# A change to a kernel

A Trainium2 kernel in raw Bass. Each change is traced through the code before it is run; then its result is given, and at the end why.

## The inputs

From the reference program:

~~~python
D_MODEL = 1024
BATCH = 1
SEQ = 512
DEPTH = 1
DEC_BATCH = 8
DEC_SEQ = 4
PAST_LEN = 2048
PAGE_SIZE = 128
HEAD_DIM = 64
HEADS_PER_GROUP = 8
DIL_GROUPS = ((128, 1), (512, 4), (2048, 16))
N_DIL = len(DIL_GROUPS)
N_ATTN_HEADS = N_DIL * HEADS_PER_GROUP
ATTN_WIDTH = N_ATTN_HEADS * HEAD_DIM
ATTN_OUT = HEADS_PER_GROUP * HEAD_DIM
ROT_DIM = HEAD_DIM // 4
ROPE_THETA = 500000.0
QUERY_BLOCK = 128
CONV_WIDTH = D_MODEL
CONV_K = 3
N_EXPERT_GROUPS = 4
EXPERTS_PER_GROUP = 4
TOP_K_IN_GROUP = 2
D_EXPERT = 512
RMS_EPS = 1e-6
IN_COLS = 3 * CONV_WIDTH + 3 * ATTN_WIDTH + 2 * D_MODEL
kernel_name = 'hybrid_conv_dilattn_hmoe_step'
~~~

The reference program's inputs, by name, type and shape:

~~~text
x_prompt: float32 [1, 512, 1024]
x_sample: float32 [8, 4, 1024]
cache_k1: float32 [1, 8, 128, 8, 64]
cache_v1: float32 [1, 8, 128, 8, 64]
cache_k2: float32 [1, 8, 512, 8, 64]
cache_v2: float32 [1, 8, 512, 8, 64]
cache_k3: float32 [1, 8, 2048, 8, 64]
cache_v3: float32 [1, 8, 2048, 8, 64]
state_conv: float32 [1, 8, 2, 1024]
c_prompt: float32 [1, 1024]
c_sample: float32 [8, 1024]
norm1_g: float32 [1, 1024]
norm2_g: float32 [1, 1024]
normf_g: float32 [1024]
w_ada: float32 [1, 1024, 6144]
b_ada: float32 [1, 6144]
w_in: float32 [1, 1024, 9728]
conv_w: float32 [1, 3, 1024]
w_conv_out: float32 [1, 1024, 1024]
w_attn_out: float32 [1, 512, 1024]
w_o: float32 [1, 1024, 1024]
w_rg: float32 [1, 1024, 4]
b_rg: float32 [1, 4]
w_re: float32 [1, 1024, 16]
b_re: float32 [1, 16]
w1: float32 [1, 4, 4, 1024, 512]
w3: float32 [1, 4, 4, 1024, 512]
w2: float32 [1, 4, 4, 512, 1024]
~~~

## The kernel

This version passes the check below. Parts that the changes do not touch are left out, as marked.

~~~python
from contextlib import ExitStack
import concourse.bass as bass
from concourse import mybir
F32 = mybir.dt.float32
F32R = mybir.dt.float32r
BF16 = mybir.dt.bfloat16
U16 = mybir.dt.uint16
I32 = mybir.dt.int32
ALU = mybir.AluOpType
ACT = mybir.ActivationFunctionType
AX = mybir.AxisListType
P = 128
D = 1024
KC = D // P
SEQ = 512
DEC_B, DEC_T = 8, 4
NS = DEC_B * DEC_T
NT = SEQ + NS
HALF = NT // 2
TILES = SEQ // P
# ... lines 21 to 23 left out
AC = HEADS * HD // P
WINDOWS = (128, 512, 2048)
SCALE = HD ** -0.5
EPS = 1e-6
NEG = -3.0e38
NE, DE = 16, 512
# ... lines 30 to 34 left out
TABLE = 32
# ... lines 36 to 43 left out
A0, C0 = B_P, B_P + A_P
D0 = C0 + C_P
# ... lines 46 to 54 stand in the diff
KEYS_P = SEQ + 2 * P
KEYS_S = 2 * SEQ + P + GROUPS * NS
ROT = 8
def _build(nc, x_prompt, x_sample, cache_k1, cache_v1, cache_k2, cache_v2, cache_k3, cache_v3,
# ... lines 59 to 70 left out
    class Region:
        def __init__(self, at):
            self.at = at
        def __call__(self, name, shape, dt=F32):
            n = 2 if dt in (BF16, U16) else 4
            for s in shape[1:]:
                n *= s
            t = nc.alloc_sbuf_tensor_at(name, shape, dt, offset=self.at)
            self.at += -(-n // 32) * 32
            assert self.at <= top, (name, self.at, top)
            return t
# ... lines 82 to 91 stand in the diff
    stat = keep("stat", [P, 8])
    rstd = keep("rstd", [P, 8])
# ... lines 94 to 102 stand in the diff
    wlo = keep("wlo", [P, RING, KC, P], F32R)
    c_region = keep.at
    QB = keep("QB", [P, GROUPS, AC, DEC_B, NS])
    kTn = keep("kTn", [P, GROUPS, AC, NS])
# ... lines 107 to 117 stand in the diff
    maskp = r("maskp", [P, TILES, KEYS_P], U16)
    qT = r("qT", [P, 2, GROUPS, NT])
    kT = r("kT", [P, 2, GROUPS, NT])
# ... lines 121 to 128 left out
    nb = r("nb", [P, 2])
# ... lines 130 to 183 left out
    toks = r("toks", [NS, 3, D])
    wr = r("wr", [P, KC, 20])
    tri = r("tri", [P, P])
    tri_b = r("tri_b", [P, P], BF16)
# ... lines 188 to 194 stand in the diff
    lgT = Region(sqj_at)("lgT", [20, 2, P])
    r = Region(h2_at)
    h2 = r("h2", [P, TILES + 1, D])
    lg_at = r.at
# ... lines 199 to 226 left out
    e2Lo = Region(e2_at)("e2Lo", [P, 2, FC, D], F32R)
    r = Region(h2_at)
    e2Hi = r("e2Hi", [P, FC, D], F32R)
    hidHi = r("hidHi", [P, FC, TS], F32R)
# ... lines 231 to 238 stand in the diff
    yb2 = r("yb2", [P, TILES + 1, D])
    junk3 = r("junk3", [P, D])
    psum = nc.alloc_psum_tensor("psum", [P, 8, 512], F32)
    BANK_S, BANK_PT, BANK_O, BANK_KV, BANK_MISC = 2, 4, 5, 6, 7
# ... lines 243 to 245 left out
    wada = w_ada[0].rearrange("(k p) n -> p k n", p=P)
# ... lines 247 to 253 left out
    w2_v = w2[0].rearrange("g e (k p) f -> (g e) p k f", p=P)
    xp_v = x_prompt[0].rearrange("(n b a) d -> a b n d", b=4, a=TILES)
# ... lines 256 to 261 stand in the diff
            g, kv = divmod(j, 3)
            col = COL_Q + GROUPS * AC * P * kv + AC * P * g + P * c
            return win[:, :, col:col + P]
        if m < C0:
            f, j = divmod(m - A0, 3)
            return win[:, :, D * j + P * f:D * j + P * f + P]
        assert m >= D0
        return wo[:, :, P * (m - D0):P * (m - D0) + P]
# ... lines 270 to 278 left out
    for g in (2, 1):
# ... lines 280 to 282 left out
        for b in range(DEC_B):
            for kv in range(1 if g == 2 else 2):
                for i in range(parts):
                    src = caches[g][kv][0, b, DEC_T + i * n:DEC_T + (i + 1) * n].rearrange("r h d -> (r h d)")
                    dst = sample_kv[g][kv][0, b, i * n:(i + 1) * n].rearrange("r h d -> (r h d)")
                    SHIFTS.append((dst.rearrange("(x y) -> x y", x=64), src.rearrange("(x y) -> x y", x=64)))
    for kv in range(2):
        src = caches[0][kv][0, :, DEC_T:].rearrange("b r h d -> b (r h d)")
        dst = sample_kv[0][kv][0, :, 0:WINDOWS[0] - DEC_T].rearrange("b r h d -> b (r h d)")
# ... lines 292 to 299 left out
        half, kv, j, g = kv_units[w]
# ... lines 301 to 319 left out
    with ExitStack() as ctx:
        def sem(name):
            return ctx.enter_context(nc.semaphore(name))
# ... lines 323 to 329 stand in the diff
        first_ev = sem("first_ev")
        ada_pe = sem("ada_pe")
        ada_ev = sem("ada_ev")
        mrow_done = sem("mrow_done")
        mT_pe = sem("mT_pe")
        sq_done = sem("sq_done")
        ms_done = sem("ms_done")
        sqrt_done = sem("sqrt_done")
# ... lines 338 to 344 stand in the diff
        dve_local = sem("dve_local")
        hi_done = sem("hi_done")
# ... lines 347 to 360 left out
        misc_ev = sem("misc_ev")
# ... lines 362 to 405 left out
        late_in = sem("late_in")
# ... lines 407 to 465 left out
        def misc_use(G, part):
            m = G // 2
# ... lines 468 to 475 stand in the diff
        def _(sp):
            sp.dma_start(ident[:, :], k_ident).then_inc(cst_in, 16)
            sp.dma_start(ctok[0:1, :], c_prompt).then_inc(cst_in, 16)
            sp.dma_start(ctok[1:9, :], c_sample).then_inc(cst_in, 16)
            sp.dma_start(rows[0:48, :], b_ada[0].rearrange("(c p) -> c p", p=P)).then_inc(cst_in, 16)
            sp.dma_start(rows[48:56, :], norm1_g[0].rearrange("(c p) -> c p", p=P)).then_inc(cst_in, 16)
# ... lines 482 to 511 stand in the diff
                else:
# ... lines 513 to 517 left out
                    sp.dma_start(zdst, zsrc.to_broadcast([TS, 2 * (n1 - n0), 512])).then_inc(xz_out, 16)
            for m in range(C0, C0 + RING):
                sp.wait_ge(lo_done, m - RING + 1)
                src, dst = branch_source(m - C0, slice(0, P))
                sp.dma_start(dst, src).then_inc(raw_in[m % RING], 16)
# ... lines 523 to 527 left out
            for w, (half, kv, j, g) in enumerate(kv_units):
# ... lines 529 to 535 left out
                src = cache_source(w)
                dst = kvr[:, w % RING, 0:kv_tiles(g) * 512]
                if g == 2:
                    dst = dst.rearrange("p (r n) -> p r n", n=512)
                sp.dma_start(dst, src).then_inc(kv_in[w % RING], 16)
            def shift_v3(b, j):
                n = (WINDOWS[2] - DEC_T) // 4
                src = cache_v3[0, b, DEC_T + j * n:DEC_T + (j + 1) * n].rearrange("b r h d -> (b r h d)")
                dst = v3_s[0, b, j * n:(j + 1) * n].rearrange("b r h d -> (b r h d)")
                sp.dma_start(dst.rearrange("(x y) -> x y", x=64), src.rearrange("(x y) -> x y", x=64))\
                    .then_inc(shift_out, 16)
            with sp.Fori(0, KC - 1) as f:
                for j in range(RING):
                    shift_v3(bass.ds(f, 1), j)
                    sp.wait_ge(lo_done, 4 * f + (C0 + j + 1))
                    src, dst = branch_source(j, bass.ds(f * P + P, P))
                    sp.dma_start(dst, src).then_inc(raw_in[j], 16)
            for m in range(D0, N_P):
                sp.wait_ge(lo_done, m - RING + 1)
                sp.dma_start(wraw[:, m % RING], piece_source(m)).then_inc(raw_in[m % RING], 16)
                if m == D0 + RING - 1:
                    sp.wait_ge(grp, 2 * D0)
                    sp.wait_ge(g_lo, 2 * KC)
                    for a in range(TILES):
                        for b in range(4):
                            sp.dma_start(x2[32 * b:32 * b + 32, a, :], xp_v[a, b]).then_inc(xr_in, 16)
                    sp.dma_start(x2[0:NS, TILES, :], xs_v).then_inc(xr_in, 16)
            sp.dma_start(tri[:, :], k_tri).then_inc(late_in, 16)
            sp.dma_start(cst[:, :], k_small).then_inc(late_in, 16)
            sp.dma_start(sel[:, :], k_sel).then_inc(late_in, 16)
            sp.dma_start(wr[:, :, 0:4], w_rg[0].rearrange("(k p) n -> p k n", p=P)).then_inc(late_in, 16)
            sp.dma_start(wr[:, :, 4:20], w_re[0].rearrange("(k p) n -> p k n", p=P)).then_inc(late_in, 16)
            sp.dma_start(br[:, 0:4], b_rg.to_broadcast([P, 4])).then_inc(late_in, 16)
            sp.dma_start(br[:, 4:20], b_re.to_broadcast([P, 16])).then_inc(late_in, 16)
            sp.dma_start(e1[:, 0], w1_v[0]).then_inc(e1_in[0], 16)
            sp.dma_start(e3[:, 0], w3_v[0]).then_inc(e3_in[0], 16)
            sp.dma_start(e1[:, 1], w1_v[1]).then_inc(e1_in[1], 16)
# ... lines 573 to 587 stand in the diff
            sp.wait_ge(h2_done, TILES + 1)
            sp.dma_start(tokt[:, 0, :], normf_g.rearrange("(a n) -> a n", a=1).to_broadcast([P, D])).then_inc(nf_in, 16)
# ... lines 590 to 593 left out
            with sp.Fori(1, pairs) as jp:
                for q in range(2):
                    e = sp.value_load(tab[0:1, bass.ds(2 * jp + q, 1)], min_val=0, max_val=NE - 1)
                    sp.wait_ge(a_pe, 2 * jp + (q - 1))
                    sp.dma_start(e1[:, q], w1_v[bass.ds(e, 1)].rearrange("e p k f -> (e p) k f")).then_inc(e1_in[q], 16)
                    sp.wait_ge(ab_pe, 2 * jp + (q + 1))
                    sp.dma_start(e3[:, q], w3_v[bass.ds(e, 1)].rearrange("e p k f -> (e p) k f")).then_inc(e3_in[q], 16)
# ... lines 601 to 619 left out
        def _(pe):
            pe.wait_ge(cst_in, 128)
            pe.transpose(psum[:, 0, 0:88], rows[:, :], ident[0:88, 0:88]).then_inc(first_T, 1)
            pe.wait_ge(silu_done, 1)
            for k in range(KC):
                mm = pe.transpose(psum[:, 1, 16 * k:16 * k + 9], ctok[:, P * k:P * k + P], ident[0:9, 0:9])
            mm.then_inc(first_T, 1)
# ... lines 627 to 667 stand in the diff
                mm.then_inc(grp, 1)
            def keys_values_T(G):
# ... lines 670 to 673 left out
                if kind(m) == "k":
# ... lines 675 to 677 left out
                    src = kT[:, c % 2, g, :]
                else:
# ... lines 680 to 682 left out
                    src = vf[:, :]
# ... lines 684 to 688 left out
                at = 0 if kind(m) == "k" else NS * g
# ... lines 690 to 740 left out
            for G in range(2 * C0):
                m, t = divmod(G, 2)
                if misc_use(G, 0):
# ... lines 744 to 762 stand in the diff
                mm = pe.transpose(psum[0:18, 6 + k // 4, P * (k % 4):P * (k % 4) + P], last2[:, k, :], ident[:, :])
# ... lines 764 to 838 left out
            with pe.Fori(0, KC) as f:
                for j in range(RING):
# ... lines 841 to 843 left out
                    xhi, xlo = ((ybHi, ybLo), (hHi, hLo), (oHi, oLo), (hHi, hLo))[j]
# ... lines 845 to 854 left out
            for m in range(D0, N_P):
# ... lines 856 to 861 left out
                if 1 <= f < 5:
# ... lines 863 to 865 left out
                    src, rows_n = (bcp, P) if f % 2 else (bcs, NS)
# ... lines 867 to 889 left out
            pe.wait_ge(late_in, 128)
# ... lines 891 to 902 left out
                    router_T(tt - 2)
# ... lines 904 to 915 stand in the diff
                for s in range(tt + 1):
                    kk = P if s < TILES else NS
                    pe.matmul(psum[0:n, 5, 16 * tt:16 * tt + 16], (ones_b if s < tt else tri_b)[0:kk, 0:n],
                              chosen[0:kk, s, :], start=(s == 0), stop=(s == tt))
            for s in range(TILES + 1):
                kk = P if s < TILES else NS
# ... lines 922 to 930 stand in the diff
                        mm = pe.matmul(psum[0:rows_n, banks[n], :], sel[:, cols], gate2[:, 512 * n:512 * n + 512],
# ... lines 932 to 935 left out
            pe.sem_inc(ab_pe, 2)
            pe.sem_inc(ye_pe, 4)
            pe.sem_inc(xgT_pe, 1)
# ... lines 939 to 946 left out
            with pe.Fori(0, pairs) as jp:
                for q in range(2):
# ... lines 949 to 962 left out
                    for n in range(2):
# ... lines 964 to 972 left out
                                               start=(part == 0 and fc == 0), stop=(part == 2 and fc == FC - 1))
# ... lines 974 to 979 stand in the diff
            act.wait_ge(x_in, 16 * (4 * TILES + 1))
            for tt in range(TILES + 1):
                n = P if tt < TILES else NS
                if tt:
                    act.wait_ge(sq_done, tt)
                act.activation(junk[0:n, :], xt[0:n, tt, :], ACT.Square,
                               accum_out=stat[0:n, tt:tt + 1]).then_inc(sq_done, 1)
            act.wait_ge(ms_done, 1)
            act.activation(rstd[:, :], stat[:, :], ACT.Sqrt).then_inc(sqrt_done, 1)
            act.wait_ge(rec_done, 1)
# ... lines 990 to 996 stand in the diff
                    act.wait_ge(grp, pe_groups)
# ... lines 998 to 1022 stand in the diff
                    if m + LEAD < C0:
                        split_hi_at(m + LEAD)
                    if 2 <= m < B_P + 2 and kind(m - 2) == "v":
# ... lines 1026 to 1031 left out
                        act.activation(Vt[:, c % 2, :, g, :], psum[:, BANK_KV, :].rearrange("p (a n) -> p a n", n=P),
                                       ACT.Copy).then_inc(vt_ev, 1)
# ... lines 1034 to 1052 left out
                if kind(m) in "qkvu":
                    act.wait_ge(grp, G + 1)
                    if kind(m) in "qk":
# ... lines 1056 to 1058 left out
                        dst = rb[:, t, :]
                    elif kind(m) == "v":
                        if m >= 3:
                            act.wait_ge(kn_pe, 2 * (m // 3))
                        dst = vf[:, HALF * t:HALF * t + HALF]
                    else:
# ... lines 1065 to 1067 left out
                        dst = u_sb[:, t, :]
# ... lines 1069 to 1118 left out
            for tt in range(TILES + 1):
# ... lines 1120 to 1123 left out
                src = psum[:, 2 * (tt % 2):2 * (tt % 2) + 2, :].rearrange("p b (k n) -> p (b k) n", n=P)
# ... lines 1125 to 1134 left out
            with act.Fori(0, pairs) as jp:
                for q in range(2):
# ... lines 1137 to 1150 left out
                    act.dma_start(y_rows[bass.ds((2 * jp + q) * TS, TS), :], yev[:, q, :]).then_inc(ye_out[q], 16)
            def first_choice(tt):
                n = P if tt < TILES else NS
                act.wait_ge(yg_in[tt], 32)
                act.activation(ya[0:n, tt], ya[0:n, tt], ACT.Copy, scale=cw[0:n, 0, tt:tt + 1]).then_inc(ya_done, 1)
            first_choice(0)
            for tt in range(TILES + 2):
                if tt:
# ... lines 1159 to 1163 left out
                    act.activation(junk3[0:n, :], x2[0:n, a, :], ACT.Square,
                                   accum_out=stat[0:n, a:a + 1]).then_inc(f_sq, 1)
                if tt < TILES:
                    first_choice(tt + 1)
# ... lines 1168 to 1174 stand in the diff
            local = [0]
            def own(ins):
                local[0] += 1
# ... lines 1178 to 1189 stand in the diff
            dve.wait_ge(first_ev, 3)
            def split_lo(slot, count):
# ... lines 1192 to 1251 stand in the diff
                g, kv = divmod(j, 3)
                R = 4 * (m // 3) + 2 * kv + t
# ... lines 1254 to 1258 left out
                dve.tensor_tensor((kT if kv else qT)[:, c % 2, g, HALF * t:HALF * t + HALF], t1[:, t, :],
                                  shb[:, t, :], ALU.add).then_inc(rope_done, 1)
# ... lines 1261 to 1291 left out
            for G in range(2 * C0):
# ... lines 1293 to 1314 left out
                if t == 0:
# ... lines 1316 to 1322 left out
                    if u:
# ... lines 1324 to 1331 left out
                        dve.tensor_tensor_reduce(out=pr[:, s], in0=score[:, 0:KEYS_P], in1=maskp[:, a].bitcast(BF16),
                                                 scale=1.0, scalar=NEG, op0=ALU.add, op1=ALU.max,
                                                 accum_out=nmx[:, s:s + 1]).then_inc(s_mx, 1)
                        dve.wait_ge(s_mx, n + 1)
                        dve.tensor_scalar(nb[:, s:s + 1], nmx[:, s:s + 1], -SCALE, None, ALU.mult).then_inc(s_nb, 1)
                else:
                    u = unit_at(step)
                    if u:
# ... lines 1340 to 1342 left out
                        dve.tensor_scalar(pr[:, s], pr[:, s], ri[:, s:s + 1], None, ALU.mult).then_inc(p_done, 1)
                    u = unit_at(step - 1)
                    if u:
                        dve.wait_ge(ptb_pe, u[0] + 1)
                        if u[0] >= 1:
# ... lines 1348 to 1363 stand in the diff
                    R = 4 * (m // 3) + 2 * (m % 3) + t
                    dve.wait_ge(bank_free[t], m + 1)
# ... lines 1366 to 1414 left out
            for half in range(2):
# ... lines 1416 to 1429 left out
                for hh in range(2):
                    part = slice(HD * hh, HD * hh + HD)
                    src = psum[part, 4, 0:P].rearrange("p (k j n) -> p k j n", k=AC, j=4)[:, :, :, 4 * hh:4 * hh + 4]
# ... lines 1433 to 1583 left out
            dve.sem_inc(slot_done, 1)
            shape = [1, TABLE, NE]
# ... lines 1586 to 1592 left out
            own(dve.tensor_tensor(eidf[:, 32:32 + more], ends[0:1, 4, NE - 1:NE].to_broadcast([1, more]),
                                  cst[0:1, 16:16 + more], ALU.is_gt))
            own(dve.tensor_reduce(eidf[:, 47:48], eidf[:, 32:32 + more], AX.X, ALU.add))
# ... lines 1596 to 1605 stand in the diff
            dve.wait_ge(rt_act, 2)
            own(dve.tensor_scalar(rs1[:, 1], rs1[:, 0], 1.0, None, ALU.add))
            own(dve.reciprocal(rs1[:, 2], rs1[:, 1]))
            own(dve.tensor_tensor(cw[:, 0], rs1[:, 6], rs1[:, 2], ALU.mult))
            own(dve.tensor_tensor(cw[:, 1], cw[:, 0], rs1[:, 0], ALU.mult))
            pairs = dve.value_load(tab[0:1, TABLE:TABLE + 1], min_val=NE // 2, max_val=MAX_PAIRS)
            dve.sem_inc(hid_done, 2)
            dve.sem_inc(ye_ev1, 1)
# ... lines 1614 to 1771 left out
def _constants():
# ... lines 1773 to 1799 left out
    for half in range(2):
# ... lines 1801 to 1806 left out
        own = (new // DEC_T)[None, :] == 4 * half + j[:, None]
# ... lines 1808 to 1810 left out
    small = np.zeros((P, 96), np.float32)
    small[:, 0:4] = [4, 3, 2, 1]
    small[:, 8:8 + COUNT_STEPS] = TS * np.arange(1, COUNT_STEPS + 1)
    small[:, 16:32] = 2 * np.arange(16)
    small[:, 32:32 + TABLE] = np.arange(TABLE) - NE
# ... lines 1816 to 1824 stand in the diff
    }
# ... lines 1826 to 1836 left out
    for i, shape in enumerate(_OUTS):
# ... lines 1838 to 1841 left out
~~~

## The check

Each version is built for the chip and then run in the instruction-level simulator with its race detector on. The run must end, and the outputs must be finite and agree with the reference within bounds. A version can fail by a data race, a semaphore race, a deadlock, NaN or inf, wrong values, a read of memory that it has not written, or a refusal by the build. The simulator fills memory that was never written with NaN and refuses most reads of bytes that still belong to an earlier tile. The race detector takes semaphore waits and drains, with what follows from them, as order. Queue order serves between TensorE's matmuls and transposes, except in the row-tile case below; on another engine it does not order a compute instruction's write after an earlier compute instruction's read, whatever the distance. It also counts as data races, when nothing orders them, two engines on one PSUM bank and 32-partition quadrant, reads included; two matmuls from different row tiles of one tiling mode into one bank and quadrant; and two Pool instructions in which different Q7 cores both read or both write the same 16 partitions, the cores being counted from each operand's start partition. A wait on an engine's compute instruction covers its earlier compute instructions. Most reads of SBUF or PSUM bytes last written under another tensor's name are refused, padding included.

## Change 1, to the kernel above

~~~diff
--- before.py
+++ after.py
@@ -46,9 +46,11 @@
 N_P = D0 + D_P
 RING = 4
 LEAD = 3
-ADA_FIRST = 2 * KC
-ADA_MID = 5 * KC
-ADA_ALL = 6 * KC
+BLOCK = 512
+ADA_FIRST = (0, 2, 1, 3)
+ADA_MID = (4, 5, 6, 7, 8, 9)
+ADA_LAST = (10, 11)
+ADA_AT = {5 * i + 3: nb for i, nb in enumerate(ADA_MID)}
 SLOTS_B = 2 * 9
 STEPS = 9
 UNITS = 2 * TILES
@@ -82,10 +84,11 @@
     keep = Region(base)
     ident = keep("ident", [P, P])
     small = keep("small", [P, 96])
-    cT = keep("cT", [P, KC, 9])
+    fold = keep("fold", [P, 32])
+    cT = keep("cT", [P, KC, 32])
     stT = keep("stT", [P, KC, 2 * DEC_B])
-    modT = keep("modT", [P, ADA_MID, 9])
-    mrow = keep("mrow", [9, 2, 2 * P])
+    modT = keep("modT", [P, 5 * KC, 9])
+    mrow = keep("mrow", [P, BLOCK])
     A1 = keep("A1", [P, KC, 9])
     A2 = keep("A2", [P, KC, 9])
     last2 = keep("last2", [P, KC, 2 + 2 * DEC_B])
@@ -94,9 +97,10 @@
     oT_at = keep.at
     oT = keep("oT", [P, AC, NT])
     yb_at = keep.at
-    adar = Region(yb_at)("adar", [P, RING, KC, P])
+    adar = Region(yb_at)("adar", [P, RING, 2, BLOCK])
     yb = keep("yb", [P, KC, NT])
     hHi = keep("hHi", [P, KC, NT], F32R)
+    hraw = Region(keep.at)("hraw", [P, KC, NT])
     hLo = keep("hLo", [P, KC, NT], F32R)
     wraw = keep("wraw", [P, RING, KC, P])
     whi = keep("whi", [P, RING, KC, P], F32R)
@@ -107,11 +111,12 @@
     Vn = keep("Vn", [GROUPS * NS, AC, P])
     r = Region(keep.at)
     xt = r("xt", [P, TILES + 1, D])
-    hraw = r("hraw", [P, 2, KC, P])
     junk = r("junk", [P, D])
     ctok = r("ctok", [9, D])
     sttok = r("sttok", [2 * DEC_B, D])
     rows = r("rows", [88, P])
+    adarB = r("adarB", [P, RING, 2, BLOCK])
+    xT = r("xT", [P, KC, NT])
     r = Region(keep.at)
     ropec = r("ropec", [P, NT])
     ropes = r("ropes", [P, NT])
@@ -188,7 +193,7 @@
     ones_b = r("ones_b", [P, P], BF16)
     br = r("br", [P, 20])
     cst = r("cst", [P, 96])
-    sel = r("sel", [9, P + NS])
+    sel = r("sel", [P, P + NS])
     sqp = r("sqp", [P, TILES + 1, KC])
     sqj_at = r.at
     sqj = r("sqj", [P, TILES + 1, P], BF16)
@@ -231,8 +236,8 @@
     assert r.at <= lg_at
     r = Region(h2T_at)
     h2T = r("h2T", [P, 2, KC, P])
-    gate2 = r("gate2", [9, D])
-    adar2 = r("adar2", [P, RING, KC, P])
+    gate2 = r("gate2", [P, D])
+    adar2 = r("adar2", [P, RING, 2, BLOCK])
     assert r.at <= x2_at
     r = Region(oT_at)
     ya = r("ya", [P, TILES + 1, D])
@@ -256,6 +261,8 @@
     yp_v = y_prompt[0].rearrange("(n b a) d -> a b n d", b=4, a=TILES)
     xs_v = x_sample.rearrange("b q d -> (b q) d")
     ys_v = y_sample.rearrange("b q d -> (b q) d")
+    def ada_source(nb, j):
+        return wada[:, 2 * j:2 * j + 2, BLOCK * nb:BLOCK * nb + BLOCK]
     def piece_source(m):
         if m < A0:
             c, j = divmod(m, 9)
@@ -323,7 +330,10 @@
         cst_in = sem("cst_in")
         x_in = sem("x_in")
         rope_in = sem("rope_in")
-        ada_in = [sem(f"ada_in{k}") for k in range(RING)]
+        ada_in = [sem("ada_in0"), sem("ada_in1")]
+        a1_done = sem("a1_done")
+        xT_ev = [sem("xT_ev0"), sem("xT_ev1")]
+        hsam_done = sem("hsam_done")
         raw_in = [sem(f"raw_in{k}") for k in range(RING)]
         silu_done = sem("silu_done")
         first_T = sem("first_T")
@@ -338,7 +348,6 @@
         xn_done = sem("xn_done")
         xT_pe = sem("xT_pe")
         rec_done = sem("rec_done")
-        hraw_act = sem("hraw_act")
         hraw_done = sem("hraw_done")
         hhi_done = sem("hhi_done")
         hlo_done = sem("hlo_done")
@@ -468,8 +477,8 @@
             if part == 0:
                 return G % 2 == 0 and 2 <= m < B_P + 2 and kind(m - 2) in "kv"
             if part == 1:
-                return G % 2 == 1 and m < ADA_MID - ADA_FIRST
-            return G % 2 == 0 and 1 <= m <= ADA_MID - ADA_FIRST
+                return G % 2 == 1 and m in ADA_AT
+            return G % 2 == 0 and m - 1 in ADA_AT
         MISC = {(G, q): misc_before(G, q) for G in range(2 * C0) for q in range(3) if misc_use(G, q)}
         MISC_ALL = len(MISC)
         @block.sync
@@ -482,30 +491,30 @@
             sp.dma_start(rows[56:64, :], norm2_g[0].rearrange("(c p) -> c p", p=P)).then_inc(cst_in, 16)
             sp.dma_start(rows[64:88, :], conv_w[0].rearrange("j (c p) -> (j c) p", p=P)).then_inc(cst_in, 16)
             sp.dma_start(sttok[:, :], state_conv[0].rearrange("b r d -> (b r) d")).then_inc(cst_in, 16)
-            for k in range(RING):
-                sp.dma_start(adar[:, k], wada[:, :, P * k:P * k + P]).then_inc(ada_in[k], 16)
-            for a in range(TILES):
-                for b in range(4):
-                    sp.dma_start(xt[32 * b:32 * b + 32, a, :], xp_v[a, b]).then_inc(x_in, 16)
-            sp.dma_start(xt[0:NS, TILES, :], xs_v).then_inc(x_in, 16)
-            with sp.Fori(1, ADA_FIRST // RING) as i:
-                for k in range(RING):
-                    sp.wait_ge(ada_pe, 4 * i + (k - 3))
-                    sp.dma_start(adar[:, k], wada[:, :, bass.ds((4 * i + k) * P, P)]).then_inc(ada_in[k], 16)
+            for i, nb in enumerate(ADA_FIRST):
+                if i == 2:
+                    for m in range(RING):
+                        sp.dma_start(wraw[:, m], piece_source(m)).then_inc(raw_in[m], 16)
+                if i >= 2:
+                    sp.wait_ge(ada_pe, i - 1)
+                for j in range(RING):
+                    sp.dma_start((adar, adarB)[i % 2][:, j], ada_source(nb, j))\
+                        .then_inc(ada_in[i % 2], 16)
             for m in range(C0):
                 if m == RING:
-                    sp.wait_ge(hlo_done, TILES + 1)
+                    sp.wait_ge(hlo_done, KC)
                     sp.wait_ge(first_ev, 3)
                     sp.dma_start(ropec[:, :], k_ropec).then_inc(rope_in, 16)
                     sp.dma_start(ropes[:, :], k_ropes).then_inc(rope_in, 16)
                     sp.dma_start(maskp[:, :, :], k_maskp).then_inc(rope_in, 16)
                 if m >= RING:
                     sp.wait_ge(lo_done, m - RING + 1)
-                sp.dma_start(wraw[:, m % RING], piece_source(m)).then_inc(raw_in[m % RING], 16)
-                if m < ADA_MID - ADA_FIRST:
-                    n = ADA_FIRST + m
-                    sp.wait_ge(ada_pe, n - RING + 1)
-                    sp.dma_start(adar[:, n % RING], wada[:, :, P * n:P * n + P]).then_inc(ada_in[n % RING], 16)
+                    sp.dma_start(wraw[:, m % RING], piece_source(m)).then_inc(raw_in[m % RING], 16)
+                if m + 2 in ADA_AT:
+                    nb = ADA_AT[m + 2]
+                    sp.wait_ge(ada_pe, nb)
+                    for j in range(RING):
+                        sp.dma_start(adar[:, j], ada_source(nb, j)).then_inc(ada_in[0], 16)
                 if m < SHIFTS_AB:
                     dst, src = SHIFTS[m]
                     sp.dma_start(dst, src).then_inc(shift_out, 16)
@@ -573,15 +582,15 @@
             for j in range(RING):
                 shift_v3(slice(KC - 1, KC), j)
             sp.wait_ge(grp, 2 * N_P)
-            sp.dma_start(gate2[:, :], b_ada[0:1, 5 * D:6 * D].to_broadcast([9, D])).then_inc(late_in, 16)
-            for n in range(ADA_MID, ADA_MID + RING):
-                sp.dma_start(adar2[:, n % RING], wada[:, :, P * n:P * n + P]).then_inc(ada_in[n % RING], 16)
+            sp.dma_start(gate2[0:NS, :], b_ada[0:1, 5 * D:6 * D].to_broadcast([NS, D])).then_inc(late_in, 16)
+            for j in range(RING):
+                sp.dma_start(adar2[:, j], ada_source(ADA_LAST[0], j)).then_inc(ada_in[0], 16)
             sp.dma_start(e2[:, 0], w2_v[0]).then_inc(e2_in[0], 16)
             sp.dma_start(e3[:, 1], w3_v[1]).then_inc(e3_in[1], 16)
             sp.dma_start(e2[:, 1], w2_v[1]).then_inc(e2_in[1], 16)
-            for n in range(ADA_MID + RING, ADA_ALL):
-                sp.wait_ge(ada_pe, n - RING + 1)
-                sp.dma_start(adar2[:, n % RING], wada[:, :, P * n:P * n + P]).then_inc(ada_in[n % RING], 16)
+            sp.wait_ge(ada_pe, ADA_LAST[0] + 1)
+            for j in range(RING):
+                sp.dma_start(adar2[:, j], ada_source(ADA_LAST[1], j)).then_inc(ada_in[0], 16)
             sp.wait_ge(disp_out, 160)
             sp.dma_start(xg[:, 0, :], x_rows[0:TS, :]).then_inc(xg_in[0], 16)
             sp.dma_start(xg[:, 1, :], x_rows[TS:2 * TS, :]).then_inc(xg_in[1], 16)
@@ -627,41 +636,50 @@
             for k in range(KC):
                 mm = pe.transpose(psum[:, 2, 16 * k:16 * k + 16], sttok[:, P * k:P * k + P], ident[0:16, 0:16])
             mm.then_inc(first_T, 1)
-            def modulation(slot, out, ring=adar):
-                for k in range(KC):
-                    mm = pe.matmul(out, cT[:, k, :], ring[:, slot, k, :], start=(k == 0), stop=(k == KC - 1))
+            def modulation(bank, ring):
+                for kk in range(2):
+                    for j in range(RING):
+                        mm = pe.matmul(psum[NS * j:NS * j + NS, bank, :], cT[:, 2 * j + kk, :], ring[:, j, kk, :],
+                                       start=(kk == 0), stop=(kk == 1))
                 mm.then_inc(ada_pe, 1)
-            def modulation_T(src, out):
-                return pe.transpose(out, src, ident[0:9, 0:9])
+            def modulation_T(bank):
+                for c in range(RING):
+                    mm = pe.matmul(psum[:, bank, 16 * c:16 * c + 9], mrow[:, P * c:P * c + P], fold[:, 0:9],
+                                   start=True, stop=True)
+                mm.then_inc(mT_pe, 1)
+            def first_modulation(i):
+                pe.wait_ge(ada_in[i % 2], 64 * (i // 2 + 1))
+                if i >= 2:
+                    pe.wait_ge(mrow_done, i - 1)
+                modulation(4 + i % 2, (adar, adarB)[i % 2])
+                pe.wait_ge(mrow_done, i + 1)
+                if i >= 2:
+                    pe.wait_ge(ada_ev, i - 1)
+                modulation_T(6 + i % 2)
             pe.wait_ge(first_ev, 3)
-            with pe.Fori(0, ADA_FIRST // RING) as i:
-                for k in range(RING):
-                    pe.wait_ge(ada_in[k], 16 * i + 16)
-                    if k % 2 == 0:
-                        pe.wait_ge(mrow_done, 2 * i + (k // 2 + 1))
-                    modulation(k, psum[0:9, 4 + k // 2, P * (k % 2):P * (k % 2) + P])
-                for h in range(2):
-                    pe.wait_ge(mrow_done, 2 * i + (h + 3))
-                    pe.wait_ge(ada_ev, 2 * i + (h + 1))
-                    for k in range(2):
-                        mm = pe.matmul(psum[:, 6 + h, 16 * k:16 * k + 9], mrow[:, h, P * k:P * k + P], ident[0:9, 0:9],
-                                       start=True, stop=True)
-                    mm.then_inc(mT_pe, 1)
+            for i in range(2):
+                first_modulation(i)
             for tt in range(TILES + 1):
                 n = P if tt < TILES else NS
                 pe.wait_ge(xn_done, tt + 1)
                 if tt >= 2:
-                    pe.wait_ge(hraw_done, tt - 1)
-                    pe.wait_ge(hraw_act, min(tt - 1, TILES))
+                    pe.wait_ge(xT_ev[0], tt - 1)
+                    pe.wait_ge(xT_ev[1], tt - 1)
                 for k in range(KC):
                     mm = pe.transpose(psum[:, 2 * (tt % 2) + k // 4, P * (k % 4):P * (k % 4) + n],
                                       xt[0:n, tt, P * k:P * k + P], ident[0:n, 0:n])
                 mm.then_inc(xT_pe, 1)
-            def project(m, slot, xhi, xlo, t, k_n=KC, free=None):
+            for i in range(2, 4):
+                first_modulation(i)
+            pe.wait_ge(xT_ev[0], TILES + 1)
+            pe.wait_ge(xT_ev[1], TILES + 1)
+            def project(m, slot, xhi, xlo, t, k_n=KC, free=None, fresh=False):
                 if free is not None:
                     pe.wait_ge(bank_free[t], free)
                 cols = slice(HALF * t, HALF * t + HALF)
                 for k in range(k_n):
+                    if fresh:
+                        pe.wait_ge(hlo_done, k + 1)
                     for n, (w, x) in enumerate(((whi, xhi), (wlo, xhi), (whi, xlo))):
                         mm = pe.matmul(psum[:, t, 0:HALF], w[:, slot, k, :], x[:, k, cols],
                                        start=(k == 0 and n == 0), stop=(k == k_n - 1 and n == 2))
@@ -744,19 +762,16 @@
                     keys_values_T(G)
                 attend(G)
                 if misc_use(G, 1):
-                    n = ADA_FIRST + m
                     if MISC[G, 1] > 0:
                         pe.wait_ge(misc_ev, MISC[G, 1])
-                    pe.wait_ge(ada_in[n % RING], 16 * (n // RING + 1))
-                    modulation(n % RING, psum[0:9, BANK_MISC, 0:P])
+                    pe.wait_ge(ada_in[0], 64 * (ADA_AT[m] - 1))
+                    modulation(BANK_MISC, adar)
                 if misc_use(G, 2):
                     pe.wait_ge(misc_ev, MISC[G, 2])
-                    modulation_T(mrow[:, m % 2, 0:P], psum[:, BANK_MISC, 0:9]).then_inc(mT_pe, 1)
+                    modulation_T(BANK_MISC)
                 if t == 0:
                     pe.wait_ge(lo_done, m + 1)
-                if G == 0:
-                    pe.wait_ge(hlo_done, TILES + 1)
-                project(m, m % RING, hHi, hLo, t, free=m if m >= 1 else None)
+                project(m, m % RING, hHi, hLo, t, free=m if m >= 1 else None, fresh=G == 0)
             pe.wait_ge(cu_done, 2 * KC)
             pe.wait_ge(misc_ev, MISC_ALL)
             for k in range(KC):
@@ -904,12 +919,10 @@
             router(TILES)
             router_T(TILES - 1)
             router_T(TILES)
-            def last_gate_rows(n):
-                pe.wait_ge(ada_in[n % RING], 16 * (n // RING + 1))
-                at = n - ADA_MID
-                modulation(n % RING, psum[0:9, 2 + at // 4, P * (at % 4):P * (at % 4) + P], adar2)
-            for n in range(ADA_MID, ADA_MID + 3):
-                last_gate_rows(n)
+            def last_gate_rows(nb):
+                pe.wait_ge(ada_in[0], 64 * (nb - 1))
+                modulation(2 + nb - ADA_LAST[0], adar2)
+            last_gate_rows(ADA_LAST[0])
             pe.wait_ge(oh_done, 1)
             for tt in range(TILES + 1):
                 n = P if tt < TILES else NS
@@ -922,9 +935,8 @@
                 mm = pe.matmul(psum[:, 6, 0:16], ones_b[0:kk, :], chosen[0:kk, s, :],
                                start=(s == 0), stop=(s == TILES))
             mm.then_inc(pos_pe, 1)
-            for n in range(ADA_MID + 3, ADA_ALL):
-                last_gate_rows(n)
-            pe.wait_ge(mrow_done, 3 + ADA_FIRST // 2)
+            last_gate_rows(ADA_LAST[1])
+            pe.wait_ge(mrow_done, len(ADA_FIRST) + 3)
             def last_gate():
                 for banks, cols, rows_n in (((6, 7), slice(0, P), P), ((3, 5), slice(P, P + NS), NS)):
                     for n in range(2):
@@ -974,6 +986,10 @@
                         mm.then_inc(ye_pe, 1)
         @block.scalar
         def _(act):
+            for a in range(TILES):
+                for b in range(4):
+                    act.dma_start(xt[32 * b:32 * b + 32, a, :], xp_v[a, b]).then_inc(x_in, 16)
+            act.dma_start(xt[0:NS, TILES, :], xs_v).then_inc(x_in, 16)
             act.wait_ge(cst_in, 128)
             act.activation(ctok[:, :], ctok[:, :], ACT.Silu).then_inc(silu_done, 1)
             act.wait_ge(first_ev, 1)
@@ -990,7 +1006,6 @@
             for tt in range(TILES + 1):
                 n = P if tt < TILES else NS
                 act.activation(xt[0:n, tt, :], xt[0:n, tt, :], ACT.Copy, scale=rstd[0:n, tt:tt + 1]).then_inc(xn_done, 1)
-            act.wait_ge(rec_done, 2)
             def split_hi(m, slot, count, pe_groups):
                 act.wait_ge(raw_in[slot], count)
                 if pe_groups is not None:
@@ -998,25 +1013,26 @@
                 act.activation(whi[:, slot], wraw[:, slot], ACT.Copy).then_inc(hi_done, 1)
             def split_hi_at(m):
                 split_hi(m, m % RING, 16 * (m // RING + 1), 2 * (m - RING + 1) if m >= RING else None)
-            def modulate(tt):
-                if tt < TILES:
-                    act.wait_ge(xT_pe, tt + 1)
-                    if tt >= 2:
-                        act.wait_ge(hlo_done, tt - 1)
-                    for k in range(KC // 2, KC):
-                        ins = act.activation(hraw[:, tt % 2, k, :],
-                                             psum[:, 2 * (tt % 2) + 1, P * (k % 4):P * (k % 4) + P], ACT.Identity,
-                                             bias=modT[:, k, 0:1], scale=A1[:, k, 0:1])
-                    ins.then_inc(hraw_act, 1)
-            modulate(0)
             for tt in range(TILES + 1):
                 n = P if tt < TILES else NS
-                modulate(tt + 1)
-                act.wait_ge(hraw_act, min(tt + 1, TILES))
-                act.wait_ge(hraw_done, tt + 1)
-                act.activation(hHi[:, :, P * tt:P * tt + n], hraw[:, tt % 2, :, 0:n], ACT.Copy).then_inc(hhi_done, 1)
-                if 1 <= tt <= LEAD:
-                    split_hi_at(tt - 1)
+                act.wait_ge(xT_pe, tt + 1)
+                act.activation(xT[:, 4:8, P * tt:P * tt + n],
+                               psum[:, 2 * (tt % 2) + 1, :].rearrange("p (k n) -> p k n", n=P)[:, :, 0:n],
+                               ACT.Copy).then_inc(xT_ev[1], 1)
+            split_hi_at(0)
+            for half in range(2):
+                act.wait_ge(a1_done, half + 1)
+                act.wait_ge(xT_ev[0], TILES + 1)
+                act.wait_ge(xT_ev[1], TILES + 1)
+                for k in range(4 * half, 4 * half + 4):
+                    act.activation(hHi[:, k, 0:SEQ], xT[:, k, 0:SEQ], ACT.Identity,
+                                   bias=modT[:, k, 0:1], scale=A1[:, k, 0:1]).then_inc(hhi_done, 1)
+                act.wait_ge(hsam_done, half + 1)
+                act.activation(hHi[:, 4 * half:4 * half + 4, SEQ:NT], hraw[:, 4 * half:4 * half + 4, SEQ:NT],
+                               ACT.Copy).then_inc(hhi_done, 1)
+                if half == 0:
+                    for m in range(1, LEAD):
+                        split_hi_at(m)
             for G in range(2 * C0):
                 m, t = divmod(G, 2)
                 if t == 0:
@@ -1168,7 +1184,7 @@
                 if tt:
                     act.wait_ge(ms_done, a + 3)
                     act.activation(rstd[0:n, a:a + 1], stat[0:n, a:a + 1], ACT.Sqrt).then_inc(sqrt_done, 1)
-                    act.wait_ge(rec_done, a + 3)
+                    act.wait_ge(rec_done, a + 2)
                     act.activation(x2[0:n, a, :], x2[0:n, a, :], ACT.Copy, scale=rstd[0:n, a:a + 1]).then_inc(xn_done, 1)
         @block.vector
         def _(dve):
@@ -1178,12 +1194,13 @@
                 ins.then_inc(dve_local, 1)
                 dve.wait_ge(dve_local, local[0])
             own(dve.memset(stat[:, :], 1.0))
-            dve.sem_inc(ada_ev, 2)
-            dve.sem_inc(mrow_done, 2)
+            own(dve.memset(cT[:, :, :], 0.0))
+            dve.wait_ge(cst_in, 128)
+            own(dve.tensor_reduce(fold[:, :], ident[:, :].rearrange("p (j i) -> p i j", j=RING), AX.X, ALU.add))
             dve.wait_ge(first_T, 1)
             dve.tensor_copy(small[:, 0:88], psum[:, 0, 0:88]).then_inc(first_ev, 1)
             dve.wait_ge(first_T, 2)
-            dve.tensor_copy(cT[:, :, :], psum[:, 1, 0:128].rearrange("p (k n) -> p k n", n=16)[:, :, 0:9])\
+            dve.tensor_copy(cT[:, :, 0:9], psum[:, 1, 0:128].rearrange("p (k n) -> p k n", n=16)[:, :, 0:9])\
                .then_inc(first_ev, 1)
             dve.wait_ge(first_T, 3)
             dve.tensor_copy(stT[:, :, :], psum[:, 2, 0:128].rearrange("p (k n) -> p k n", n=16)).then_inc(first_ev, 1)
@@ -1192,60 +1209,63 @@
                 dve.wait_ge(hi_done, count)
                 dve.tensor_tensor(wlo[:, slot], wraw[:, slot], whi[:, slot].bitcast(F32), ALU.subtract)\
                    .then_inc(lo_done, 1)
-            for i in range(ADA_FIRST // RING):
-                for h in range(2):
-                    dve.wait_ge(ada_pe, 4 * i + 2 * h + 2)
-                    dve.tensor_copy(mrow[:, h, :], psum[0:9, 4 + h, 0:2 * P]).then_inc(mrow_done, 1)
-                for h in range(2):
-                    dve.wait_ge(mT_pe, 2 * i + h + 1)
-                    n = 4 * i + 2 * h
-                    dve.tensor_tensor(modT[:, n:n + 2, :],
-                                      psum[:, 6 + h, 0:32].rearrange("p (k n) -> p k n", n=16)[:, :, 0:9],
-                                      small[:, n:n + 2].unsqueeze(2).to_broadcast([P, 2, 9]),
-                                      ALU.add).then_inc(ada_ev, 1)
-                if i == 0:
-                    dve.wait_ge(sq_done, TILES + 1)
-                    dve.tensor_scalar(stat[:, :], stat[:, :], 1.0 / D, EPS, ALU.mult, ALU.add).then_inc(ms_done, 1)
-                    dve.wait_ge(sqrt_done, 1)
-                    dve.reciprocal(rstd[:, :], rstd[:, :]).then_inc(rec_done, 1)
-            dve.wait_ge(ada_ev, 2 + ADA_FIRST // 2)
-            own(dve.tensor_scalar(A1[:, :, :], modT[:, KC:2 * KC, :], 1.0, None, ALU.add))
-            own(dve.tensor_tensor(A1[:, :, :], A1[:, :, :], small[:, 48:56].unsqueeze(2).to_broadcast([P, KC, 9]),
-                                  ALU.mult))
-            dve.sem_inc(rec_done, 1)
-            def modulate(tt):
-                if tt > TILES:
-                    return
-                s = tt % 2
+            def modulation_rows(i, bank):
+                dve.wait_ge(ada_pe, i + 1)
+                if i >= 1:
+                    dve.wait_ge(mT_pe, i)
+                dve.tensor_copy(mrow[:, :], psum[:, bank, :]).then_inc(mrow_done, 1)
+            def modulation_columns(i, blk, bank):
+                dve.wait_ge(mT_pe, i + 1)
+                return dve.tensor_tensor(modT[:, 4 * blk:4 * blk + 4, :],
+                                         psum[:, bank, 0:64].rearrange("p (k n) -> p k n", n=16)[:, :, 0:9],
+                                         small[:, 4 * blk:4 * blk + 4].unsqueeze(2).to_broadcast([P, 4, 9]), ALU.add)
+            def first_modulation(i):
+                modulation_rows(i, 4 + i % 2)
+                modulation_columns(i, ADA_FIRST[i], 6 + i % 2).then_inc(ada_ev, 1)
+            def modulate(half):
+                ks = slice(4 * half, 4 * half + 4)
+                dve.wait_ge(ada_ev, 2 * half + 2)
+                own(dve.tensor_scalar(A1[:, ks, :], modT[:, KC + 4 * half:KC + 4 * half + 4, :], 1.0, None, ALU.add))
+                dve.tensor_tensor(A1[:, ks, :], A1[:, ks, :],
+                                  small[:, 48 + 4 * half:52 + 4 * half].unsqueeze(2).to_broadcast([P, 4, 9]),
+                                  ALU.mult).then_inc(a1_done, 1)
+                dve.wait_ge(a1_done, half + 1)
+                dve.wait_ge(xT_ev[0], TILES + 1)
+                dve.wait_ge(xT_ev[1], TILES + 1)
+                src = xT[:, ks, SEQ:NT].rearrange("p k (b q) -> p k b q", q=DEC_T)
+                dst = hraw[:, ks, SEQ:NT].rearrange("p k (b q) -> p k b q", q=DEC_T)
+                shape = [P, 4, DEC_B, DEC_T]
+                own(dve.tensor_tensor(dst, src, A1[:, ks, 1:9].unsqueeze(3).to_broadcast(shape), ALU.mult))
+                dve.tensor_tensor(dst, dst, modT[:, ks, 1:9].unsqueeze(3).to_broadcast(shape), ALU.add)\
+                   .then_inc(hsam_done, 1)
+                for k in range(4 * half, 4 * half + 4):
+                    dve.tensor_scalar(hraw[:, k, 0:SEQ], xT[:, k, 0:SEQ], A1[:, k, 0:1], modT[:, k, 0:1],
+                                      ALU.mult, ALU.add).then_inc(hraw_done, 1)
+                dve.wait_ge(hsam_done, half + 1)
+                dve.wait_ge(hhi_done, 5 * half + 5)
+                for k in range(4 * half, 4 * half + 4):
+                    dve.wait_ge(hraw_done, k + 1)
+                    dve.tensor_tensor(hLo[:, k, :], hraw[:, k, :], hHi[:, k, :].bitcast(F32), ALU.subtract)\
+                       .then_inc(hlo_done, 1)
+            for i in range(2):
+                first_modulation(i)
+            dve.wait_ge(sq_done, TILES + 1)
+            dve.tensor_scalar(stat[:, :], stat[:, :], 1.0 / D, EPS, ALU.mult, ALU.add).then_inc(ms_done, 1)
+            dve.wait_ge(sqrt_done, 1)
+            dve.reciprocal(rstd[:, :], rstd[:, :]).then_inc(rec_done, 1)
+            for tt in range(TILES + 1):
+                n = P if tt < TILES else NS
                 dve.wait_ge(xT_pe, tt + 1)
-                if tt >= 2:
-                    dve.wait_ge(hlo_done, tt - 1)
-                if tt < TILES:
-                    for k in range(KC // 2):
-                        ins = dve.tensor_scalar(hraw[:, s, k, :], psum[:, 2 * s, P * k:P * k + P],
-                                                A1[:, k, 0:1], modT[:, k, 0:1], ALU.mult, ALU.add)
-                    ins.then_inc(hraw_done, 1)
-                else:
-                    for k in range(0, KC, 4):
-                        src = psum[:, 2 * s + k // 4, :].rearrange("p (k n) -> p k n", n=P)[:, :, 0:NS]\
-                            .rearrange("p k (b q) -> p k b q", q=DEC_T)
-                        dst = hraw[:, s, k:k + 4, 0:NS].rearrange("p k (b q) -> p k b q", q=DEC_T)
-                        shape = [P, 4, DEC_B, DEC_T]
-                        own(dve.tensor_tensor(dst, src, A1[:, k:k + 4, 1:9].unsqueeze(3).to_broadcast(shape), ALU.mult))
-                        own(dve.tensor_tensor(dst, dst, modT[:, k:k + 4, 1:9].unsqueeze(3).to_broadcast(shape),
-                                              ALU.add))
-                    dve.sem_inc(hraw_done, 1)
+                dve.tensor_copy(xT[:, 0:4, P * tt:P * tt + n],
+                                psum[:, 2 * (tt % 2), :].rearrange("p (k n) -> p k n", n=P)[:, :, 0:n])\
+                   .then_inc(xT_ev[0], 1)
+            split_lo(0, 1)
             modulate(0)
-            for tt in range(TILES + 1):
-                s, n = tt % 2, P if tt < TILES else NS
-                modulate(tt + 1)
-                dve.wait_ge(hraw_done, tt + 1)
-                dve.wait_ge(hraw_act, min(tt + 1, TILES))
-                dve.wait_ge(hhi_done, tt + 1)
-                dve.tensor_tensor(hLo[:, :, P * tt:P * tt + n], hraw[:, s, :, 0:n],
-                                  hHi[:, :, P * tt:P * tt + n].bitcast(F32), ALU.subtract).then_inc(hlo_done, 1)
-                if 1 <= tt <= LEAD:
-                    split_lo((tt - 1) % RING, tt)
+            for i in range(2, 4):
+                first_modulation(i)
+            for m in range(1, LEAD):
+                split_lo(m, m + 1)
+            modulate(1)
             def rope_add(G):
                 m, t = divmod(G, 2)
                 c, j = divmod(m, 9)
@@ -1348,16 +1368,13 @@
                             dve.wait_ge(pvb_pe, u[0])
                         dve.tensor_copy(pTb[:, :], psum[:, BANK_PT, 0:3 * P]).then_inc(ptb_ev, 1)
                     if misc_use(G, 1):
-                        n = ADA_FIRST + m
-                        dve.wait_ge(ada_pe, n + 1)
-                        if m >= 2:
-                            dve.wait_ge(mT_pe, ADA_FIRST // 2 + m - 1)
-                        dve.tensor_copy(mrow[:, (m + 1) % 2, 0:P], psum[0:9, BANK_MISC, 0:P]).then_inc(misc_ev, 1)
+                        blk = ADA_AT[m]
+                        dve.wait_ge(ada_pe, blk + 1)
+                        dve.wait_ge(mT_pe, blk)
+                        dve.tensor_copy(mrow[:, :], psum[:, BANK_MISC, :]).then_inc(misc_ev, 1)
                 if misc_use(G, 2):
-                    n = ADA_FIRST + m - 1
-                    dve.wait_ge(mT_pe, ADA_FIRST // 2 + m)
-                    dve.tensor_scalar(modT[:, n, :], psum[:, BANK_MISC, 0:9], small[:, n:n + 1], None,
-                                      ALU.add).then_inc(misc_ev, 1)
+                    blk = ADA_AT[m - 1]
+                    modulation_columns(blk, blk, BANK_MISC).then_inc(misc_ev, 1)
                 if G >= 1 and kind((G - 1) // 2) in "qk":
                     rope_add(G - 1)
                 if kind(m) in "qk":
@@ -1596,10 +1613,12 @@
             own(dve.tensor_scalar(eidf[:, 47:48], eidf[:, 47:48], float(NE // 2), None, ALU.add))
             own(dve.tensor_copy(tab[:, TABLE:TABLE + 1], eidf[:, 47:48]))
             dve.sem_inc(tab_done, 1)
-            dve.wait_ge(ada_pe, ADA_ALL)
+            dve.wait_ge(ada_pe, 12)
             dve.wait_ge(late_in, 128)
-            dve.tensor_tensor(gate2[:, :], psum[0:9, 2:4, :].rearrange("p b n -> p (b n)"), gate2[:, :], ALU.add)\
-               .then_inc(mrow_done, 1)
+            rows4 = psum[:, 2:4, :].rearrange("p b n -> p (b n)")
+            dve.tensor_tensor(gate2[0:NS, :], rows4[0:NS, :], gate2[0:NS, :], ALU.add).then_inc(mrow_done, 1)
+            dve.tensor_copy(gate2[NS:2 * NS, :], rows4[NS:2 * NS, :]).then_inc(mrow_done, 1)
+            dve.tensor_copy(gate2[2 * NS:P, :], rows4[2 * NS:P, :]).then_inc(mrow_done, 1)
             dve.wait_ge(rt_act, 1)
             own(dve.tensor_reduce(rs1[:, 5], rt[:, 1], AX.X, ALU.add))
             own(dve.reciprocal(rs1[:, 6], rs1[:, 5]))
@@ -1816,9 +1835,10 @@
     small[:, 64:64 + NE] = NE - 1 - np.arange(NE)
     small[:, 80:80 + NE] = np.arange(NE)
     bf = lambda a: (np.ascontiguousarray(a).view(np.uint32) >> 16).astype(np.uint16)
-    sel = np.zeros((9, P + NS), np.float32)
-    sel[0, 0:P] = 1
-    sel[1 + np.arange(NS) // DEC_T, P + np.arange(NS)] = 1
+    sel = np.zeros((P, P + NS), np.float32)
+    for j in range(RING):
+        sel[NS * j, 0:P] = 1
+        sel[NS * j + 1 + np.arange(NS) // DEC_T, P + np.arange(NS)] = 1
     return {
         "k_ident": np.eye(P, dtype=np.float32), "k_tri": np.triu(np.ones((P, P), np.float32), 1), "k_sel": sel,
         "k_small": small, "k_ropec": ropec, "k_ropes": ropes, "k_maskp": bf(maskp), "k_masks": bf(masks),
~~~

### Trace

1. Hunks in order.
- Constants: `BLOCK`, tuples `ADA_FIRST/MID/LAST`, and `ADA_AT` = {3:4, 8:5, 13:6, 18:7, 23:8, 28:9}.
- SBUF keep: new `fold`; `cT` 32 wide; `mrow` [P,512]; `adar` [P,4,2,512] over `yb`; `hraw` over `hLo`.
- SBUF temporary region: `adarB` and `xT`.
- Late region: `sel` and `gate2` at 128 partitions, `adar2` reshaped.
- Semaphores: two `ada_in`, plus `a1_done`, `xT_ev`, `hsam_done`; `hraw_act` removed.
- `misc_use` parts 1 and 2.
- SP: loads by 512-column blocks; the first four `wraw` pieces moved early.
- PE: column-tiled modulation in banks 4/5 and 7, folded transposes in 6/7, `fresh` waits, late gate rows in banks 2/3.
- ACT: issues the x DMAs, copies to `xT`, writes `hHi` per k.
- DVE: `fold`, rows and columns, `modulate(half)`, `gate2` in three parts. `rec_done` wait becomes a+2.
- Constants: `k_sel` is replicated four times.

2. Space. Keep: ident 512, small 384, fold 128, cT 1024, stT 512, modT 1440, mrow 2048, A1+A2 576, last2 576, stat+rstd 64, oT 8704, yb+hHi+hLo 52224, the three weight rings 49152, QB 12288, kTn 1536, Vn 2048. The sum is 133216. First region: 20480+3·4096+512+16384+17408 = 67072. Total 200288 plus an unprinted base, against about 208 KiB usable (212992). Over 12 KB remain. `gate2`, `adar2` and `sel` keep their bytes per partition.

3. Names. `nb` is also a tensor that DVE uses. SP's `for i, nb in enumerate(ADA_FIRST)` is local to SP's function, `last_gate_rows(nb)` is a parameter, and DVE's new code uses `blk`. DVE's `nb[:, s:s + 1]` still finds the tensor.

4. Modulation arithmetic. DMA j brings K-tiles 2j and 2j+1. The matmul pairs `cT[:, 2*j+kk, :]` with `ring[:, j, kk, :]` into partitions 32j..32j+31. Each quadrant gets start at kk=0 and stop at kk=1. Do interleaved starts in one bank clear each other? The Trainium skill's PSUM page makes the zero region bank × written quadrants, and each j has its own quadrant. K is 128, so there is one row tile; start partitions 0/32/64/96 are legal column tiles. N=512 fp32 fills exactly one bank. `cT` columns 9..31 are zero by the memset, waited through `own` before columns 0:9 are written. All 128 rows of `mrow` are therefore finite.

5. Fold. `fold[p,i]` sums ident[p,32j+i] over j, giving 1 where p%32==i. It reads `ident` after `cst_in` 128 (eight DMAs). PE reads it after `first_ev` 3, which follows on DVE. The product with `mrow` adds the four quadrants into 9 columns. The four start=True matmuls share a bank but none accumulates, so cleared bits harm nothing. DVE reads only 0:9 of each 16.

6. Startup counts. `ada_in[0]` is 64 at i=0 and 128 at i=2; `ada_in[1]` likewise for i=1,3. PE waits 64,64,128,128. SP reloads at i=2 after `ada_pe` 1 and at i=3 after 2, so no batch overlaps another on one semaphore. DVE writes `mrow` for i after `mT_pe` i. PE at i=2 waits `mrow_done` 1 (bank 4 free) and `ada_ev` 1 (bank 6 free); i=3 waits 2 and 2. The removed credits `sem_inc(ada_ev, 2)` and `sem_inc(mrow_done, 2)` are matched by the absent waits at i<2.

7. Block order 0,2,1,3. After `ada_ev` 2, chunks 0-3 and 8-11 are present, which half 0 needs: `modT[:, KC + 4 * half...]` and shifts 0-3. Half 1 waits 4 and has 4-7 and 12-15. ACT reads A1 and modT after `a1_done`, which is behind both.

8. The xT path. PE transposes into banks 0/1 or 2/3. DVE reads the even bank, ACT the odd one; different banks do not collide. PE waits both `xT_ev` to tt-1 before reuse at tt=2..4, and both to 5 before projecting into banks 0/1. At tt=4, n=32 lands in SEQ:NT, so xT is fully written. Both readers wait both counts at 5.

9. hraw over hLo. Is hraw read after hLo has overwritten it? DVE waits `hhi_done` 5 (four plus the sample copy) and `hsam_done`, so ACT's sample read in half 0 is over. Instruction k reads `hraw[:, k, :]` and writes `hLo[:, k, :]` in place. Half 1 touches k 4..7 only and waits 10. PE's `fresh` waits k+1 up to 8, and hLo implies hHi. ACT's and DVE's separate affine results may differ in rounding, but hLo subtracts the actual hHi, so the sum still represents hraw.

10. Cycle check at startup. ACT: scale xt, copy xT, `split_hi_at(0)`, then half 0 needs `a1_done` 1. DVE: blocks 0,2, reciprocal, xT, `split_lo(0,1)`, modulate(0), blocks 1,3, splits 1,2 (issued by ACT after half 0), modulate(1). PE: blocks 0,2, transposes, blocks 1,3, project. SP has sent wraw 0..3 before its first `ada_pe` wait. No loop is found. ACT's piece 3 comes at m=0 from `m + LEAD`.

11. Middle blocks. Block 4: SP at m=1 waits `ada_pe` 4, and the count reaches 192; PE at G=7 waits 64·3. Block 5: SP at m=6 waits `ada_pe` 5, which PE gives at G=7. ACT at m=3 needs piece 6, and SP issued it before that wait, so the tight order holds. Block 9: SP at m=26 waits 9 from G=47, needing pieces to 26, already issued; PE waits 512 at m=28. DVE waits `ada_pe` blk+1 and `mT_pe` blk before overwriting `mrow`. `adar` shares bytes with `yb`, but its last read is at m=28, before the A pieces at 36.

12. Bank 7. At G=7 part 1 waits every earlier misc evacuation; at G=8 part 0 (kind(2) is v) comes before part 2, each with its MISC count. `misc_before` is left out. The MISC table is regenerated from the same `misc_use` used by PE and DVE. Startup's bank 7 read precedes DVE's hLo work, hence G=0. The A2 computation is left out; modT's last block is complete at G=58.

13. Region reuse. SP's rope and mask DMAs wait `hlo_done` 8, behind all xt reads. Later writes over adarB and xT by DVE follow `ada_pe` 4 and DVE's waits. ACT's come after `grp`, which follows PE's hlo waits; that chain also orders ACT's own earlier reads of xT.

14. Late gate. Block 10 waits 64·9=576, block 11 waits 640 after SP's `ada_pe` 11 guard. Bank 2 is now written in all quadrants before `oh_done`; its h2T evacuation must precede router(3), whose exact lines are left out. DVE reads 2/3 after `ada_pe` 12. The three gate2 parts start at 0, 32 and 64 with 32, 32 and 64 rows. Bias enters only rows 0..31; extra biased rows 9..31 meet zero rows of `sel`. PE waits `mrow_done` 4+3=7, all three parts. `late_in` remains eight DMAs, 128.

15. `rec_done` had 2 before the final phase and a+3; it now has 1 and a+2, which agrees. `x_in` stays 17 DMAs, 272, now from ACT's queue.

16. No fault follows from the printed lines. The riskiest new access is the in-place hLo write over hraw while ACT reads its sample columns, closed by `dve.wait_ge(hhi_done, 5 * half + 5)`. The remaining risk lies in left-out waits on renumbered semaphores. The forecast is a pass.

Verdict before the run: it passes the check (chance of passing: 82 in 100).

### Result

The version passed the check. It also gave the right result on a Trainium2 chip.

## Why change 1 passed

A near version deadlocked:

~~~text
DeadlockException: Deadlock detected!
simulate(): machine quiescent with 13 timeline(s) still parked — deadlock:
  Core 0: DVE waits for ACT, ACT waits for DVE.
  The program has branches, so an instruction said to be still to come may never run.
  Core 0: DVE is stuck at I-10335 (TensorScalarPtr, kernel.py:1683): f_sq (Sem248) is 1 and must be >= 2. ACT I-8198 (Activation, kernel.py:1180) would add 1, but comes 2 instructions after I-8195, where ACT is stuck; 3 more instructions would add to it.
  Core 0: ACT is stuck at I-8195 (Activation, kernel.py:1188): rec_done (Sem125) is 2 and must be >= 3. DVE I-10339 (Reciprocal, kernel.py:1689) would add 1, but comes 3 instructions after I-10335,
~~~

From that version to this one:

~~~diff
--- before.py
+++ after.py
@@ -1185,5 +1185,5 @@
                     act.wait_ge(ms_done, a + 3)
                     act.activation(rstd[0:n, a:a + 1], stat[0:n, a:a + 1], ACT.Sqrt).then_inc(sqrt_done, 1)
-                    act.wait_ge(rec_done, a + 3)
+                    act.wait_ge(rec_done, a + 2)
                     act.activation(x2[0:n, a, :], x2[0:n, a, :], ACT.Copy, scale=rstd[0:n, a:a + 1]).then_inc(xn_done, 1)
         @block.vector
~~~

The easy break is far from the redesigned startup. The change deletes `dve.sem_inc(rec_done, 1)` after the A1 computation together with ACT's `act.wait_ge(rec_done, 2)`. `rec_done` therefore enters the final normalisation one lower, so the absolute wait there must drop too: `act.wait_ge(rec_done, a + 2)`.

The near version kept `a + 3`. Its message shows `f_sq` at 1 and `rec_done` at 2 with 3 required, which fits a=0. The startup reciprocal gave 1 and the first final reciprocal gave 2. ACT still waits for 3 before its scaled Copy, and its next Square is behind that Copy. DVE waits for `f_sq` 2, and its next Reciprocal is behind that wait. Each engine blocks the increment that the other needs. With `a + 2` the wait at a=0 is met by the reciprocal for a=0, and later tiles step by one.

The deciding rule comes from the code and the message: a wait on a cumulative count must not ask for more than the increments that can come before it. `ms_done` lost no increment, so its `a + 3` stays. The original kernel was protected by the extra increment. This version passed the check and also gave the right result on the chip; the near version on a chip is not run.

The trace in hindsight. The forecast was right. Step 15 decided it: "it now has 1 and a+2". It rested partly on left-out lines, since the middle normalisation is not printed; the message's value 2 confirms the count.

Step 12 is false in "Startup's bank 7 read precedes DVE's hLo work". `modulate(0)` subtracts hLo for k 0..3 before `first_modulation(3)` reads bank 7; only k 4..7 come after. Its conclusion holds, because G=0 waits for `hlo_done` 8.

Steps 12 and 14 left `misc_before`, the A2 computation and the h2T evacuation open, and step 2 left the base open. The pass settles these for the check. Step 16 called the hLo overwrite riskiest, while the near failure was in the count of step 15.

To carry over. When a change removes an increment of a semaphore that is reused later, recount every later absolute wait on it, even in a distant phase, and check which engine's next increment stands behind that wait.
